# A change to a kernel

A Trainium2 kernel in Tile. Each change is traced through the code before it is run; then its result is given, and at the end why.

## The inputs

From the reference program:

~~~python
D_MODEL = 1024
BATCH = 1
SEQ = 512
DEPTH = 1
GRID_W = 64
CTX_LEN = 256
RET_HEADS = 4
RET_DK = 128
RET_DV = 128
RET_CHUNK = 128
GLA_HEADS = 4
GLA_DK = 64
GLA_DV = 128
GLA_RANK = 16
GLA_TAU = 16.0
GLA_CHUNK = 64
RET_WIDTH = RET_HEADS * RET_DV
GLA_WIDTH = GLA_HEADS * GLA_DV
D_MIX = RET_WIDTH + GLA_WIDTH
D_FF = 2816
N_MOD = 9
ROPE_BASE = 10000.0
EPS = 1e-6
IN_WIDTHS = (RET_HEADS * RET_DK, RET_HEADS * RET_DK, RET_WIDTH, RET_WIDTH,
             GLA_HEADS * GLA_DK, GLA_HEADS * GLA_DK, GLA_WIDTH, GLA_WIDTH, GLA_RANK, GLA_RANK)
IN_COLS = sum(IN_WIDTHS)
IN_SPLITS = tuple(int(v) for v in np.cumsum(IN_WIDTHS)[:-1])
N_ATTN_HEADS = 8
HEAD_DIM = 64
ATTN_WIDTH = N_ATTN_HEADS * HEAD_DIM
N_RG_BLOCKS = 8
RG_WIDTH = 512
RG_BLOCK = RG_WIDTH // N_RG_BLOCKS
MIX_WIDTH = ATTN_WIDTH + RG_WIDTH
IN_COLS_2 = 3 * ATTN_WIDTH + 2 * RG_WIDTH
DILATED_PATTERNS = ((128, 1), (512, 4), (2048, 16))
BAND_BLOCK = 64
ROPE_THETA = 10000.0
CONV_WIDTH = 4
RG_C = 8.0
def setup_inputs(seed=0):
    out = dict(first_inputs(seed))
    for name, value in second_inputs(seed + 1).items():
        if name != "x":
            out[name + "_2"] = value
    return out
def setup_inputs(seed=0):
    import zlib
    import numpy as np
    out = dict(_drawn_inputs(seed))
    spreads = {}
    factors = {'norm1_w': 5.843,
     'ret_norm_w': 6.61,
     'gla_norm_w': 6.976,
     'norm3_w': 6.271,
     'rg_a_b_2': 8.0,
     'rg_x_b_2': 8.0,
     'norm_cross_g_2': 8.0,
     'norm_mem_g_2': 6.988,
     'norm_mlp_g_2': 5.491}
    for name, (base, spread) in spreads.items():
        noise = np.random.default_rng([zlib.crc32(name.encode()), seed]).standard_normal(out[name].shape)
        drawn = base * np.exp(spread * noise) if base else spread * noise
        out[name] = jnp.asarray(drawn.astype(out[name].dtype))
    for name, factor in factors.items():
        out[name] = (out[name] * factor).astype(out[name].dtype)
    return out
~~~

## The kernel

This version passes the check below. Parts that the changes do not touch are left out, as marked.

~~~python
import heapq
import math
from contextlib import ExitStack
import numpy as np
import concourse.bass as bass
import concourse.tile as tile
from concourse import mybir
from concourse.masks import make_identity
from concourse._compat import with_exitstack
F32 = mybir.dt.float32
F32R = mybir.dt.float32r
I32 = mybir.dt.int32
U8 = mybir.dt.uint8
AF = mybir.ActivationFunctionType
ALU = mybir.AluOpType
P = 128
D = 1024
NK = D // P
NL = 512
NC = 256
DFF = 2816
NF = DFF // P
DFF2 = 4096
EPS = 1e-6
FFN1_GROUPS = (6, 6, 5, 5)
FFN2_GROUPS = (8, 7, 7)
MLP_GROUPS = (8, 8, 8, 8)
SLOTS = 60
WBUFS = 5
TAIL = 3
LEAD = 2
ALONE = 6
FIRST = 7
GROWN = 3
MOST = {"as": 2, "at": 2, "gl": 2, "gs": 4, "gx": 2, "rs": 2, "cs": 2, "ctp": 2, "rgr": 2, "rgi": 2}
LOOK = 12
LEVELS = (1, 2, 4, 8, 16, 32)
VEC = {}
_n = 0
for _name, _w in (
    ("norm1_w", 8), ("norm2_w", 8), ("norm3_w", 8), ("final_norm_w", 8),
    ("norm_mix_g_2", 8), ("norm_cross_g_2", 8), ("norm_mem_g_2", 8), ("norm_mlp_g_2", 8),
    ("norm_final_g_2", 8), ("ada_b", 72), ("ret_norm_w", 4), ("gla_norm_w", 4),
    ("gla_gate_b_f", 2), ("gla_gate_b_b", 2), ("conv_w_2", 16), ("conv_b_2", 4),
    ("rg_a_b_2", 8), ("rg_x_b_2", 8), ("rg_lambda_2", 8), ("ret_decay", 8),
# ... lines 46 to 48 left out
NVEC = _n
class View:
    def __init__(self, tile_, steps, shape, parts):
        self.tile, self.steps, self.shape, self.parts = tile_, steps, shape, parts
    def _with(self, step, probe):
        return View(self.tile, self.steps + (step,), probe.shape, self.parts)
    def _probe(self):
        return np.broadcast_to(np.int8(0), self.shape)
    def __getitem__(self, key):
        return self._with(lambda ap: ap[key], self._probe()[key])
    def rearrange(self, pattern, **sizes):
        inner = pattern.split("->")[1].replace("(", " ( ").replace(")", " ) ").split()
        n, known = self.shape[1], [sizes.get(x) for x in inner[1:]]
        rest = n // int(np.prod([x for x in known if x]))
        shape = (self.shape[0],) + tuple(x or rest for x in known)
        return self._with(lambda ap: ap.rearrange(pattern, **sizes), np.broadcast_to(np.int8(0), shape))
    def unsqueeze(self, axis):
        return self._with(lambda ap: ap.unsqueeze(axis), np.expand_dims(self._probe(), axis))
    def to_broadcast(self, shape):
        return self._with(lambda ap: ap.to_broadcast(shape), np.broadcast_to(np.int8(0), shape))
    def bitcast(self, dtype):
        return self._with(lambda ap: ap.bitcast(dtype), self._probe())
    def real(self):
        ap = self.tile.handle()
        for f in self.steps:
            ap = f(ap)
        return ap
class Planned(View):
    STRETCH = 256
    def __init__(self, make, key, dtype, shape):
        n = max(1, shape[1] // self.STRETCH) if len(shape) == 2 and key[0] != "pp" else 1
        super().__init__(self, (), tuple(shape), tuple(range(n)))
        self.make, self.key, self.dtype, self.got = make, key, dtype, None
        self.keys = (key,)
        self.writer, self.readers = [None] * n, [[] for _ in range(n)]
        self.first = self.last = None
        self.left = 0
    def __getitem__(self, key):
        v = super().__getitem__(key)
        if len(self.parts) > 1 and isinstance(key, tuple) and len(key) == 2 and isinstance(key[1], slice):
            at = range(self.shape[1])[key[1]]
            lo, hi = min(at[0], at[-1]), max(at[0], at[-1])
            v.parts = tuple(p for p in self.parts if lo < (p + 1) * self.STRETCH and hi >= p * self.STRETCH)
        return v
    def handle(self):
        if self.got is None:
            self.got = self.make()
        return self.got
class Engine:
    def __init__(self, plan, name, engine):
        self._plan, self._name, self._engine = plan, name, engine
    def __getattr__(self, method):
        def call(*args, **kwargs):
            self._plan.add(self._name, self._engine, method, args, kwargs)
        return call
TABLES = {
# ... lines 105 to 107 left out
class Plan:
    HOP = 130
    HOPS = {("PE", "ACT"): 190, ("PE", "DVE"): 190, ("DVE", "PE"): 250, ("ACT", "PE"): 250}
    CHAIN = 130
    SWITCH = 1300
    PATIENCE = 6000
    YIELD = 0.3
    TURN = 100
    STAY = 3000
    def __init__(self, tc):
        self.tc, self.ops, self.caps, self.warm, self.mark = tc, [], {}, False, 0
    def engine(self, name, engine):
        return Engine(self, name, engine)
    def tile(self, pool, shape, dtype, tag, name, bufs, spare=0, kind=None, most=0):
        self.caps[(pool.name, tag)] = bufs - spare
        t = Planned(lambda: pool.tile(shape, dtype, tag=tag, name=name, bufs=bufs), (pool.name, tag), dtype, shape)
        if most:
            t.keys += (("kind", kind),)
            self.caps[t.keys[1]] = most
        return t
# ... lines 128 to 147 left out
        tiles = {x.tile for x in ins + outs}
# ... lines 149 to 162 left out
        def cols(x):
            return int(np.prod(x.shape[1:]))
# ... lines 165 to 198 left out
        for _ in range(n):
# ... lines 200 to 220 left out
    def issue(self):
        ops, n = self.ops, len(self.ops)
        waiting = [len(o[5]) for o in ops]
        after = [[] for _ in ops]
# ... lines 225 to 350 left out
        for i in order:
# ... lines 352 to 357 left out
            for other in behind:
                self.tc.add_manual_dep(
# ... lines 360 to 362 left out
    WINDOW = 3000
@with_exitstack
def tile_two_blocks(ctx: ExitStack, tc: tile.TileContext, a: dict, out: bass.AP, dbg=None):
# ... lines 366 to 368 left out
    V, S_, G, T = (plan.engine(x, y) for x, y in (("DVE", nc.vector), ("ACT", nc.scalar), ("POOL", nc.gpsimd), ("PE", nc.tensor)))
    sync = plan.engine("SP", nc.sync)
    cp = ctx.enter_context(tc.tile_pool(name="cp", bufs=1))
    wp = ctx.enter_context(tc.tile_pool(name="wp", bufs=2))
    sp = ctx.enter_context(tc.tile_pool(name="sp", bufs=SLOTS))
    tp = ctx.enter_context(tc.tile_pool(name="tp", bufs=2))
    pp = ctx.enter_context(tc.tile_pool(name="pp", bufs=8, space=bass.MemoryType.PSUM))
    counter = [0]
    def fresh(base):
        counter[0] += 1
        return f"{base}_{counter[0]}"
    def slot(base="s"):
        return plan.tile(sp, [P, 512], F32, "s", fresh(base), SLOTS)
    def slotr(base="r"):
        return plan.tile(sp, [P, 512], F32R, "s", fresh(base), SLOTS)
    def pair(x, by=V):
        hi, lo = slotr("hi"), slotr("lo")
        split(hi, lo, x, by)
        return hi, lo
    def bank(base="p"):
        return plan.tile(pp, [P, 512], F32, "ps", fresh(base), 8, 0, base, MOST.get(base, 0))
    def wide4(base="w4"):
        return plan.tile(tp, [P, 1024], F32, "w4", fresh(base), 4)
    def small(cols, base="c", dt=F32):
        return plan.tile(cp, [P, cols], dt, fresh("t_" + base), fresh(base), 1)
    def dump(name, ap):
        if name in dbg:
            sync.dma_start(dbg[name], ap)
# ... lines 397 to 402 left out
    sync.dma_start(vec, a["vecs"])
    def col(name, i=0, n=1):
        o, w = VEC[name]
        return vec[:, o + i : o + i + n]
    def wraw(ap, cols):
        raw = plan.tile(wp, [P, 1024], F32, "wr", fresh("wr"), 6)
        sync.dma_start(raw[:, :cols], ap)
        return raw
    def wload(ap, cols=1024, by=V):
        raw = wraw(ap, cols)
        hi = plan.tile(wp, [P, 1024], F32R, "wh", fresh("wh"), WBUFS)
        lo = plan.tile(wp, [P, 1024], F32R, "wl", fresh("wl"), WBUFS)
        split(hi[:, :cols], lo[:, :cols], raw[:, :cols], by)
        return hi, lo
    def split(dst_hi, dst_lo, src, by=V):
        S_.activation(dst_hi, src, AF.Copy)
        by.tensor_tensor(dst_lo, src, dst_hi.bitcast(F32), op=ALU.subtract)
    def product(dst, x, y, start=True, stop=True):
        T.matmul(dst, x[0], y[0], start=start, stop=False)
        T.matmul(dst, x[0], y[1], start=False, stop=False)
        T.matmul(dst, x[1], y[0], start=False, stop=stop)
    def gemm(outs, lhs, rhs):
        n = len(lhs)
        for k in range(n):
            for s, o in enumerate(outs):
                T.matmul(o, lhs[k][0], rhs[s][k][0], start=(k == 0), stop=False)
                T.matmul(o, lhs[k][0], rhs[s][k][1], start=False, stop=False)
        for k in range(n):
            for s, o in enumerate(outs):
                T.matmul(o, lhs[k][1], rhs[s][k][0], start=False, stop=(k == n - 1))
    def wcols(w, n=NK, width=P):
        return [(w[0][:, k * width : (k + 1) * width], w[1][:, k * width : (k + 1) * width]) for k in range(n)]
    def wwide(ap):
        return wcols(wload(ap[:, :1024]), 4, 256) + wcols(wload(ap[:, 1024:]), 4, 256)
    def wspare(ap, width=P):
        raw, parts = wraw(ap, 1024), []
        for i in range(2):
            two = slotr("sh"), slotr("sl")
            split(*two, raw[:, 512 * i : 512 * i + 512])
            parts += wcols(two, 512 // width, width)
        return parts
    def sumsq(parts, add=True, base="ss", by=V):
        n = parts[0][0].shape[-1]
        terms = []
        for i, (x, sc) in enumerate(parts):
            q = slot(base)[:, :n]
            S_.activation(q, x, AF.Square, scale=sc)
            if add and terms and i + 1 < len(parts):
                by.tensor_tensor(terms[0], terms[0], q, op=ALU.add)
            else:
                terms.append(q)
        return terms
    def colsum(terms, dst):
        n = terms[0].shape[-1] // P
        for t in range(n):
            for i, q in enumerate(terms):
                T.matmul(dst[:, t : t + 1], q[:, t * P : (t + 1) * P], ones, start=(i == 0), stop=(i == len(terms) - 1))
    def rsqrt(m, cols):
        y = plan.tile(tp, [P, 32], F32, "rs_y", fresh("rsy"), 2)[:, :cols]
        t = plan.tile(tp, [P, 32], F32, "rs_t", fresh("rst"), 2)[:, :cols]
        V.tensor_scalar(y.bitcast(I32), m.bitcast(I32), 1, None, op0=ALU.logical_shift_right)
        V.tensor_scalar(y.bitcast(I32), y.bitcast(I32), -1, 0x5F3759DF, op0=ALU.mult, op1=ALU.add)
        for _ in range(3):
            V.tensor_mul(t, y, y)
            V.scalar_tensor_tensor(t, t, -0.5, m, op0=ALU.mult, op1=ALU.mult)
            V.scalar_tensor_tensor(y, t, 1.5, y, op0=ALU.add, op1=ALU.mult)
        return y
    def mean_eps(src, cols, scale):
        m = plan.tile(tp, [P, 32], F32, "rs_m", fresh("rsm"), 2)[:, :cols]
        V.tensor_scalar(m, src, scale, EPS, op0=ALU.mult, op1=ALU.add)
        return m
    def spread(y, n, dst):
        for t in range(n):
            T.matmul(dst[:, t * P : (t + 1) * P], y[:, t : t + 1].to_broadcast([P, P]), ident, start=True, stop=True)
    def rstd(views, by=V):
        n = views[0].shape[-1]
        st = bank("st")
        colsum(sumsq([(x, 1.0) for x in views], by=by), st)
        return rsqrt(mean_eps(st[:, : n // P], n // P, 1.0 / D), n // P)
    def rms_rstd(views, by=V):
        n = views[0].shape[-1]
        rb = bank("rb")
        spread(rstd(views, by), n // P, rb)
        return rb[:, :n]
    def factors(y, *scales):
        rb = bank("rb")
        spread(y, 4, rb)
        made = [slot("fac") for _ in scales]
        for t, sc in zip(made, scales):
            S_.activation(t, rb, AF.Copy, scale=sc)
        return made
    class Stream:
        def __init__(self, n, x):
            self.n, self.x, self.h = n, x, None
        def room(self):
            if self.n == 512:
                self.h = [(slotr("hh"), slotr("hl")) for _ in range(NK)]
            else:
                two = [slotr("h2") for _ in range(NK)]
                self.h = [(t[:, :NC], t[:, NC:]) for t in two]
    def cutp(pairs, a, b):
        if b - a == pairs[0][0].shape[-1]:
            return pairs
        return [(hi[:, a:b], lo[:, a:b]) for hi, lo in pairs]
    def fill(st, a, b, rb, gain, shift):
        for k in range(NK):
            h = slot("h")[:, : b - a]
            V.scalar_tensor_tensor(h, st.x[k][:, a:b], gain(k), rb, op0=ALU.mult, op1=ALU.mult)
            ((hi, lo),) = cutp([st.h[k]], a, b)
            S_.activation(hi, h, AF.Identity, bias=shift(k))
            V.scalar_tensor_tensor(lo, h, shift(k), hi.bitcast(F32), op0=ALU.add, op1=ALU.subtract)
    def renorm(gain, shift):
        def f(span):
            st, a, b = span
            if st.h is None or span[1] == 0:
                st.room()
            fill(st, a, b, rms_rstd([x[:, a:b] for x in st.x]), gain(st), shift(st))
        return f
    def carry(gain):
        def f(o):
            if o == 0:
                lat.room()
            hi, lo = lat.h[o]
            S_.activation(hi, lat.x[o], AF.Copy, scale=gain(o))
            V.scalar_tensor_tensor(lo, lat.x[o], gain(o), hi.bitcast(F32), op0=ALU.mult, op1=ALU.subtract)
        return f
    def tok_major(w, h, t, po):
        gemm([po], [(hh[:, t * P : (t + 1) * P], ll[:, t * P : (t + 1) * P]) for hh, ll in h], [w])
    def gemm_span(lhs, span, pairs):
        st, a, b = span
        po = bank()[:, : b - a]
        gemm([po], lhs, [cutp(pairs, a, b)])
        return po
    def project(lhs, pairs_of, update, streams, after=None, each=None, first=0):
# ... lines 537 to 551 left out
    def spans_of(streams):
        lat = streams[0]
        return [(lat, 0, 256), (lat, 256, 512), *((st, 0, st.n) for st in streams[1:])]
    def load(n, name, ap):
        per = 512 // n
        t = [slot(name) for _ in range(NK // per)]
        for k, x in enumerate(t):
            sync.dma_start(x, ap[:, per * k : per * k + per])
        return Stream(n, [t[k // per][:, (k % per) * n : (k % per + 1) * n] for k in range(NK)])
    mod = [[[small(1, "mod") for _ in range(NK)] for _ in range(2)] for c in range(2)]
    mod += [[small(NK, "mod") for _ in range(2 if c < 5 else 1)] for c in range(2, 9)]
    def ada(c, sets):
        junk = wide4("junk")
        for j in range(NK):
            w = wraw(a["ada_w"][c, j], 1024)
            for s in sets:
                V.tensor_tensor_reduce(junk, w, cond[s], 1.0, col("ada_b", NK * c + j), ALU.mult, ALU.add,
                                       accum_out=mod[c][s][:, j : j + 1])
            yield
    def ada_first(c, s, k, junk):
        w = wraw(a["ada_w"][c, k], 1024)
        V.tensor_tensor_reduce(junk, w, cond[s], 1.0, col("ada_b", NK * c + k), ALU.mult, ALU.add,
                               accum_out=mod[c][s][k])
    def gain_of(name, c, s):
        t = small(8, "gain")
        V.tensor_scalar(t, mod[c][s], 1.0, None, op0=ALU.add)
        V.tensor_mul(t, t, col(name, 0, 8))
        return lambda k: t[:, k : k + 1]
    def shift_of(c, s):
        return lambda k: mod[c][s][:, k : k + 1]
    def half_gate(c, s):
        t = small(8, "gate")
        V.tensor_scalar(t, mod[c][s], 0.5, None, op0=ALU.mult)
        return lambda k: t[:, k : k + 1]
    dp = ctx.enter_context(tc.tile_pool(name="dp", bufs=1, space=bass.MemoryType.DRAM))
    md = plan.tile(dp, [P, 4, NL], F32, "md", "md", 1)
    def memory():
        mem.room()
        for k in range(NK):
            hi, lo = mem.h[k]
            gain = col("norm_mem_g_2", k)
            S_.activation(hi, mem.x[k], AF.Copy, scale=gain)
            V.scalar_tensor_tensor(lo, mem.x[k], gain, hi.bitcast(F32), op0=ALU.mult, op1=ALU.subtract)
        ck2 = [slot("ck") for _ in range(2)]
        for u in range(4):
            po = bank()[:, :NC]
            gemm([po], wspare(a["w_ck"][u]), [mem.h])
            if u == 0:
                y = rstd(mem.x)
                rb, memf = bank("rb"), slot("fac")
                spread(y, 2, rb)
                S_.activation(memf[:, :NC], rb[:, :NC], AF.Copy)
            V.tensor_mul(ck2[u // 2][:, (u % 2) * NC : (u % 2 + 1) * NC], po, memf[:, :NC])
            yield
        cv = [slot("cv") for _ in range(2)]
        for u in range(2):
            w = wspare(a["w_cv"][u][:, :1024], 256) + wspare(a["w_cv"][u][:, 1024:], 256)
            for m in range(2):
                po = bank()[:, :256]
                tok_major(w, mem.h, m, po)
                S_.activation(cv[m][:, u * 256 : (u + 1) * 256], po, AF.Copy, scale=y[:, m : m + 1])
            yield
        for i, t in enumerate(ck2 + cv):
            sync.dma_start(md[:, i], t)
    def first_norm(st):
        rb = slot("rbs")[:, : st.n]
        S_.activation(rb, rms_rstd(st.x), AF.Copy)
        s = 0 if st is lat else 1
        junk = wide4("junk")
        st.room()
        for k in range(NK):
            gain, b = small(1, "gain"), mod[0][s][k]
            ada_first(1, s, k, junk)
            V.scalar_tensor_tensor(gain, mod[1][s][k], 1.0, col("norm1_w", k), op0=ALU.add, op1=ALU.mult)
            ada_first(0, s, k, junk)
            x = slot("xn")[:, : st.n]
            V.tensor_mul(x, st.x[k], rb)
            hi, lo = st.h[k]
            S_.activation(hi, x, AF.Identity, scale=gain, bias=b)
            S_.activation(x, x, AF.Identity, scale=gain, bias=b)
            V.tensor_sub(lo, x, hi.bitcast(F32))
            yield
    def conditions(s):
        t = wide4("cond")
        sync.dma_start(t, a["cond"][:, 1024 * s : 1024 * s + 1024])
        S_.activation(t, t, AF.Silu)
        return t
    cond = [conditions(0), None]
    lat = load(NL, "x", a["xT"])
    xt = lat.x
    mem = load(NC, "mem", a["memT"])
    early = memory()
    for _ in range(2):
        next(early)
    normal = first_norm(lat)
    sums, ups = [], []
    def begin(i, *ks):
        for k in ks:
            T.matmul(sums[i], ups[i][k][0], lat.h[k][0], start=(k == 0), stop=False)
            T.matmul(sums[i], ups[i][k][0], lat.h[k][1], start=False, stop=False)
            T.matmul(sums[i], ups[i][k][1], lat.h[k][0], start=False, stop=(k == NK - 1))
    for k in range(NK):
        next(normal)
        for i in range(len(ups)):
            begin(i, k)
        for i in range(len(ups), min(FIRST, k + 2)):
            ups.append(wcols(wload(a["ffn1_up"][i])) if i < WBUFS else wspare(a["ffn1_up"][i]))
            sums.append(bank())
            begin(i, *range(k + 1))
    for _ in early:
        pass
    ctx_ = load(NC, "ctx", a["ctxT"])
    cond[1] = conditions(1)
    def per_stream(f):
        made = {}
        def get(st):
            if st not in made:
                made[st] = f(0 if st is lat else 1)
            return made[st]
        return get
# ... lines 672 to 675 left out
        V.tensor_tensor(xa, xa, x, op=ALU.min)
        V.tensor_scalar(xa, xa, -87.0, None, op0=ALU.max)
        big = 12582912.0
        V.tensor_scalar(n, xa, 1.4426950408889634, big, op0=ALU.mult, op1=ALU.add)
# ... lines 680 to 686 left out
        V.tensor_scalar(n, n, 127.0, 8388608.0, op0=ALU.add, op1=ALU.mult)
# ... lines 688 to 690 left out
        V.tensor_scalar(z, e, 2.0, None, op0=ALU.add)
# ... lines 692 to 698 left out
        V.scalar_tensor_tensor(s, z, 2.0, s, op0=ALU.mult, op1=ALU.mult)
# ... lines 700 to 704 left out
            def finish(span, t, hi, lo, p1, p3):
                _, x, y = span
                S_.activation(t[:, x:y], p1, AF.Silu)
                V.tensor_mul(t[:, x:y], t[:, x:y], p3)
                split(hi, lo, t[:, x:y])
# ... lines 710 to 740 left out
            def update(span, o, po):
                st, x, y = span
                V.scalar_tensor_tensor(st.x[o][:, x:y], po, gate(st)(o), st.x[o][:, x:y], op0=ALU.mult, op1=ALU.add)
# ... lines 744 to 748 left out
    def ffn1_side(f):
        if f < 4:
            for _ in range(2):
                next(normal, None)
        else:
            for _ in range(4 if f < 6 else 3):
                next(rest, None)
# ... lines 756 to 763 left out
    xd = plan.tile(dp, [P, NK, NL], F32, "xd", "xd", 1)
# ... lines 765 to 771 left out
    def lead(n):
        leading[0] = n
    def fm(ap, with_ctx, evac):
        w = wcols(wload(ap))
        ps = [bank()] + ([bank()[:, :NC]] if with_ctx else [])
# ... lines 777 to 788 left out
        if with_ctx:
            evac(None, ps[1])
    def keep(dst, scale=1.0, dst_c=None):
        def f(sl, po):
            if sl is None:
                S_.activation(dst_c, po, AF.Copy)
            else:
                S_.activation(dst[:, sl], po, AF.Copy, scale=scale)
        return f
    def times(dst, factor):
        return lambda sl, po: V.tensor_mul(dst[:, sl], po, factor[:, sl])
    rank_l = slot("rankl")
# ... lines 801 to 803 left out
    gw = slot("gw")
# ... lines 805 to 809 left out
    lvl = plan.tile(sp, [P, 2048], U8, "s", "lvl", SLOTS)
# ... lines 811 to 820 left out
    for j in range(2):
        fm(a["w_gk"][j], True, keep(gk[j], 1.0, gkc[j]))
        fm(a["w_gq"][j], False, keep(gq[j], 0.125))
    def log_gate(zdir, ft, h, n, c):
        base = 32 * zdir
        pz = bank("pz")[:, :n]
# ... lines 827 to 829 left out
        S_.activation(e, pz, AF.Abs, bias=b)
        S_.activation(e, e, AF.Exp, scale=-1.0)
        S_.activation(e, e, AF.Ln, bias=1.0)
        g = slot("gg")[:, :n]
        V.tensor_scalar(g, pz, b, 0.0, op0=ALU.add, op1=ALU.min)
# ... lines 835 to 839 left out
        return c
    cum_l = [[log_gate(z, ft, rank_l, NL, slot("gc")) for z in range(2)] for ft in range(2)]
    cum_c = []
    for ft in range(2):
        c2 = slot("gcc")
        cum_c.append([log_gate(z, ft, rank_c, NC, c2[:, z * NC : (z + 1) * NC]) for z in range(2)])
    def value_units(ap, dst):
        for u in range(2):
            w = wwide(ap[u])
            for t in range(6):
                po = bank()[:, :256]
                if t < 4:
                    tok_major(w, hl_, t, po)
                else:
                    tok_major(w, hc_, t - 4, po)
                S_.activation(dst[t][:, u * 256 : (u + 1) * 256], po, AF.Copy)
    def value_pairs(ap):
        w, made = wwide(ap), []
        for t in range(6):
            po, two = bank()[:, :256], slotr("gv")
            if t < 4:
                tok_major(w, hl_, t, po)
            else:
                tok_major(w, hc_, t - 4, po)
            made.append((two[:, :256], two[:, 256:]))
            split(*made[-1], po)
        return made
    zmul = [None] * 8
    stat = plan.tile(cp, [P, 32], F32, "mstat", "mstat", 1)
    i16 = 1.0 / 16.0
    def head_out(h, o_ps, kind):
        sq = slot("osq")
        S_.activation(sq, o_ps, AF.Square)
        o = slot("o")
        S_.activation(o, o_ps, AF.Copy)
        zmul[h] = o
        return sq
    def head_stats(h, sq):
        st = bank("ost")
        colsum([sq], st)
        V.tensor_copy(stat[:, 4 * h : 4 * h + 4], st[:, :4])
    sqs = []
    for ft in range(2):
        bf, bb = cum_l[ft]
        cf, cb = cum_c[ft]
        q, k, kc = gq[ft], gk[ft], gkc[ft]
        gv = value_pairs(a["w_gv"][ft])
        fa = plan.tile(tp, [P, 6, 8], F32, "fa", fresh("fa"), 2)
        A128Q, A128K, A256Q, A256K, AXQF, AXQB = range(6)
        fc = plan.tile(tp, [P, 2, 4], F32, "fc", fresh("fc"), 2)
        V.memset(fa, 0.0)
        V.memset(fc, 0.0)
        tf, tb = bf[:, 63::64], bb[:, 0::64]
        tcf, tcb = cf[:, 63::64], cb[:, 0::64]
        for c in (0, 4):
# ... lines 895 to 897 left out
            V.tensor_copy(fa[:, A128K, c + 3 : c + 4], tb[:, c + 2 : c + 3])
        def scan(dst, src):
            n = src.shape[-1]
            V.tensor_tensor_scan(dst, onec[:, :n], src, 0.0, ALU.mult, ALU.add)
        scan(fa[:, A256Q, 5:8], tf[:, 4:7])
        scan(fa[:, A256Q, 2::-1], tb[:, 3:0:-1])
        scan(fa[:, A256K, 2::-1], tf[:, 3:0:-1])
        scan(fa[:, A256K, 5:8], tb[:, 4:7])
        scan(fa[:, AXQF, 1:8], tf[:, 0:7])
        scan(fa[:, AXQB, 6::-1], tb[:, 7:0:-1])
        scan(fc[:, 0, 2::-1], tcf[:, 3:0:-1])
        scan(fc[:, 1, 1:4], tcb[:, 0:3])
        S_.activation(fa, fa, AF.Exp, scale=i16)
        S_.activation(fc, fc, AF.Exp, scale=i16)
        def c64(x):
            return x.rearrange("p (c t) -> p c t", t=64)
        def to_edge(cum, n, edge, e):
            V.tensor_sub(c64(e), c64(cum)[:, :, edge : edge + 1].to_broadcast([P, n // 64, 64]), c64(cum))
            S_.activation(e, e, AF.Exp, scale=i16)
            return e
        def decay(cum, n):
            e = slot("dc")[:, :n]
            S_.activation(e, cum, AF.Exp, scale=i16)
            return e
        def scaled(x, e):
            V.tensor_mul(e, e, x)
            return e
        QF, QB = scaled(q, decay(bf, NL)), scaled(q, decay(bb, NL))
        KF, KB = scaled(k, to_edge(bf, NL, 63, slot("ed"))), scaled(k, to_edge(bb, NL, 0, slot("ed")))
        kx = slot("kx")
        KCF, KCB = scaled(kc, to_edge(cf, NC, 63, kx[:, :NC])), scaled(kc, to_edge(cb, NC, 0, kx[:, NC:]))
        def far(dst, src, f, c0, c1):
            V.tensor_tensor(c64(dst)[:, c0:c1], c64(src)[:, c0:c1],
                            f[:, c0:c1].unsqueeze(2).to_broadcast([P, c1 - c0, 64]), op=ALU.mult)
        Q128, K128, Q256, K256 = slot("q128"), slot("k128"), slot("q256"), slot("k256")
        for c in (0, 4):
            far(Q128, QB, fa[:, A128Q], c, c + 2)
            far(Q128, QF, fa[:, A128Q], c + 2, c + 4)
            far(K128, KF, fa[:, A128K], c, c + 2)
            far(K128, KB, fa[:, A128K], c + 2, c + 4)
        far(Q256, QB, fa[:, A256Q], 0, 4)
        far(Q256, QF, fa[:, A256Q], 4, 8)
        far(K256, KF, fa[:, A256K], 0, 4)
        far(K256, KB, fa[:, A256K], 4, 8)
        XQF, XQB = slot("xqf"), slot("xqb")
        far(XQF, QF, fa[:, AXQF], 0, 8)
        far(XQB, QB, fa[:, AXQB], 0, 8)
        far(KCF, KCF, fc[:, 0], 0, 4)
        far(KCB, KCB, fc[:, 1], 0, 4)
        over = wide4("over")
        low, high = slice(0, 64), slice(64, 128)
        for of, ob, o in ((XQF, XQB, over[:, :NL]), (KCF, KCB, over[:, NL : NL + NC])):
            sync.dma_start(o[low], of[high])
            sync.dma_start(o[high], ob[high])
            sync.dma_start(of[high], ob[low])
        ctxk, ctxq = (KCF, over[:, NL : NL + NC]), (XQF, over[:, :NL])
        pg = [[slot("pg") for _ in range(4)] for _ in range(2)]
        q2 = slot("q2")
        S_.activation(q2, q, AF.Copy, scale=2.0)
        po = [bank("go") for _ in range(2)]
        def blocks(dst, x, y, r):
            for t in range(4):
                for s in range(2):
                    c = slice(t * P + 64 * s, t * P + 64 * s + 64)
                    T.matmul(dst[64 * s : 64 * s + 64, 64 * t : 64 * t + 64], x[r, c], y[r, c], start=True, stop=True)
        pd = wide4("pd")
        halves = [slice(0, 64), slice(64, 128)]
        for t in range(4):
            both = [bank("gs") for _ in range(2)]
            tt, e0, e1 = slice(t * P, (t + 1) * P), slice(t * P, t * P + 64), slice(t * P + 64, (t + 1) * P)
            ot = slice((t ^ 1) * P, ((t ^ 1) + 1) * P)
            oh = slice(256, 512) if t < 2 else slice(0, 256)
            for x, y, rows, at, to in ((k, q2, slice(0, P), tt, tt), (KF, QF, slice(0, 64), e0, e1),
                                       (KB, QB, slice(64, P), e1, e0), (K128, Q128, slice(0, P), tt, ot),
                                       (K256, Q256, slice(0, P), tt, oh)):
                for ps, r in zip(both, halves):
                    T.matmul(ps[rows, to], x[r, at], y[r, to], start=True, stop=True)
            for hh, ps in enumerate(both):
                S_.activation(pg[hh][t], ps, AF.Copy)
        for hh, r in enumerate(halves):
            for t in range(2):
                ps = bank("gx")
                tt = slice(t * P, (t + 1) * P)
                T.matmul(ps, ctxk[hh][:, tt], ctxq[hh], start=True, stop=True)
                pc = slotr("pch"), slotr("pcl")
                split(*pc, ps)
                product(po[hh], [x[:, hh * P : (hh + 1) * P] for x in gv[4 + t]], pc, t == 0, False)
            ps = bank("gd")[:, :NC]
            blocks(ps, k, q2, r)
            S_.activation(pd[:, hh * NC : hh * NC + NC], ps, AF.Copy)
        for li, h in enumerate(LEVELS):
            def pairs(x):
                return x.rearrange("p (b s t) -> p b s t", s=2, t=h)
            nb = NL // (2 * h)
# ... lines 992 to 1002 left out
            V.tensor_mul(ka, ka, k)
            for hh in range(2):
                r = slice(64 * hh, 64 * hh + 64)
                ps = bank("gl")[:, :NC]
                blocks(ps, ka, qa, r)
                V.copy_predicated(pd[:, hh * NC : hh * NC + NC], lvl[li], ps)
        for hh in range(2):
            h = 2 * ft + hh
            for t in range(4):
                for s in range(2):
                    rows, c = slice(64 * s, 64 * s + 64), slice(hh * NC + 64 * t, hh * NC + 64 * t + 64)
                    G.tensor_copy(pg[hh][t][rows, t * P + 64 * s : t * P + 64 * s + 64], pd[rows, c])
                product(po[hh], [x[:, hh * P : (hh + 1) * P] for x in gv[t]], pair(pg[hh][t], (V, G)[t % 2]), False, t == 3)
            sqs.append((4 + h, head_out(4 + h, po[hh], 1)))
        if ft == 1:
            for x in sqs:
                head_stats(*x)
    rv = [slot("rv") for _ in range(6)]
    rq = [slot("rq") for _ in range(4)]
    rk = [slot("rk") for _ in range(4)]
    rkc2 = [slot("rkc") for _ in range(2)]
    rkc = [rkc2[i // 2][:, (i % 2) * NC : (i % 2 + 1) * NC] for i in range(4)]
    rqp, rkp, rkcp = [None] * 4, [None] * 4, []
    gcos, gsin = slot("gcos"), slot("gsin")
    sync.dma_start(gcos, a["grid_cos"])
    sync.dma_start(gsin, a["grid_sin"])
    def swapped(t):
        s = slot("sw")
        for b in range(4):
            c = b ^ 1
            sync.dma_start(s[32 * b : 32 * b + 32], t[32 * c : 32 * c + 32])
        return s
    def rotated(dst, t, cos, sin):
        s = swapped(t)
        V.tensor_mul(s, s, sin)
        V.tensor_mul(t, t, cos)
        V.tensor_add(dst, s, t)
# ... lines 1040 to 1052 left out
    for t in range(6):
        mu = plan.tile(tp, [P, 4], F32, "mu", fresh("mu"), 2)
        v3 = rv[t].rearrange("p (h e) -> p h e", e=P)
        V.tensor_reduce(mu, v3, axis=mybir.AxisListType.X, op=ALU.add)
        V.tensor_scalar(mu, mu, -1.0 / P, None, op0=ALU.mult)
        V.tensor_tensor(v3, v3, mu.unsqueeze(2).to_broadcast([P, 4, P]), op=ALU.add)
# ... lines 1059 to 1061 left out
    V.tensor_scalar(twice, ident, 1.0, None, op0=ALU.add)
# ... lines 1063 to 1067 left out
    for h in range(4):
# ... lines 1069 to 1078 left out
        po = bank("ro")
        for t in range(6):
            ps = bank("rs")
            pr = slot("pr")
            if t < 4:
                product(ps, [x[:, t * P : (t + 1) * P] for x in rkp[h]], rqp[h])
                V.tensor_mul(pr, ps, m[:, (3 - t) * P : (3 - t) * P + 512])
            else:
                c = t - 4
                at = (h % 2) * NC + c * P
                product(ps, [x[:, at : at + P] for x in rkcp[h // 2]], rqp[h])
                V.tensor_mul(pr, ps, mc[:, (1 - c) * P : (1 - c) * P + 512])
            product(po, [x[:, h * P : (h + 1) * P] for x in rvp[t]], pair(pr, V), t == 0, t == 5)
        head_stats(h, head_out(h, po, 0))
    for h in range(8):
        dump(f"o_{h}", zmul[h])
    for h in range(8):
        def ev_gate(sl, pl):
            g = slot("gt")
            S_.activation(g, pl, AF.Silu)
            c = col("ret_norm_w", h) if h < 4 else col("gla_norm_w", h - 4)
            V.scalar_tensor_tensor(zmul[h], zmul[h], c, g, op0=ALU.mult, op1=ALU.mult)
        fm(a["w_rg"][h] if h < 4 else a["w_gg"][h - 4], False, ev_gate)
    y = rsqrt(mean_eps(stat, 32, 1.0 / P), 32)
    mix = []
    for h in range(8):
        rb = bank("orb")
        spread(y[:, 4 * h : 4 * h + 4], 4, rb)
        V.tensor_mul(zmul[h], zmul[h], rb)
        mix.append(pair(zmul[h]))
    def projection(name, pairs, gate, after=None, each=None, nk=NK, first=0):
        def update(span, o, po):
            _, x, y = span
            xs = lat.x[o][:, x:y]
            if gate is None:
                V.tensor_add(xs, po, xs)
            else:
                V.scalar_tensor_tensor(xs, po, gate(o), xs, op0=ALU.mult, op1=ALU.add)
        project(lambda o: wcols(wload(a[name][o], nk * P), nk), lambda st: pairs, update, [lat], after, each, first)
# ... lines 1118 to 1140 left out
    xd2 = plan.tile(dp, [P, NK, NL], F32, "xd2", "xd2", 1)
# ... lines 1142 to 1153 left out
    V.tensor_scalar(ang, ang, invf, None, op0=ALU.mult)
# ... lines 1155 to 1172 left out
    V.scalar_tensor_tensor(psin, psin, sgn, mix1, op0=ALU.mult, op1=ALU.mult)
# ... lines 1174 to 1181 left out
        def parts(w, scale, name):
            x, hi, lo = slot(name + "t"), slotr(name + "h"), slotr(name + "l")
            fm(w, False, lambda _, pl: S_.activation(x, pl, AF.Copy, scale=scale))
            rotated(x, x, pcos, psin)
            S_.activation(hi, x, AF.Copy)
            V.tensor_sub(lo, x, hi.bitcast(F32))
            return hi, slotr(name + "s"), lo
# ... lines 1189 to 1195 left out
        for one, two in ((h0, h1), (lo, slotr("akm"))):
# ... lines 1197 to 1206 left out
    V.tensor_scalar(sp4, sp4, 4.0, None, op0=ALU.mult)
    uc = [None] * 4
    def convolve(i):
        ub = wide4("ub")
        V.memset(ub[:, 0:2], 0.0)
        V.memset(ub[:, 514:515], 0.0)
        fm(a["w2_u"][i], False, times(ub[:, 2:514], mix1))
        uc[i] = slot("uc")
        V.tensor_scalar(uc[i], ub[:, 0:512], col("conv_w_2", i), col("conv_b_2", i), op0=ALU.mult, op1=ALU.add)
        for w in range(1, 4):
            V.scalar_tensor_tensor(uc[i], ub[:, w : w + 512], col("conv_w_2", 4 * w + i), uc[i],
                                   op0=ALU.mult, op1=ALU.add)
    mix = [None] * 8
    def attend(hp):
        pt = []
        for hh in range(2):
            for i in range(4):
# ... lines 1224 to 1228 left out
                mx = plan.tile(tp, [P, 1], F32, "mx", fresh("mx"), 4)
                dn = plan.tile(tp, [P, 1], F32, "dn", fresh("dn"), 4)
# ... lines 1231 to 1242 left out
        po = bank("ao")
# ... lines 1244 to 1255 left out
        made = []
# ... lines 1257 to 1287 left out
    def gated(i):
        gy = slot("gy")
        fm(a["w2_y"][i], False, times(gy, mix1))
        S_.activation(gy, gy, AF.Gelu_apprx_tanh)
        V.tensor_mul(gy, gy, rec[i])
        dump(f"rec_{i}", gy)
        mix[4 + i] = pair(gy)
    def values():
        for u in range(2):
            w = wwide(a["w2_v"][u])
            for t in range(4):
                po = bank()[:, :256]
                tok_major(w, lat.h, t, po)
                S_.activation(av[t][:, u * 256 : (u + 1) * 256], po, AF.Copy, scale=mixf[:, t : t + 1])
# ... lines 1302 to 1325 left out
        w, po = wcols(wload(a["w2_out"][o])), bank()
# ... lines 1327 to 1330 left out
    for o, (w, po) in enumerate(begun):
# ... lines 1332 to 1346 left out
    for h in range(4):
        pt = []
        for i in range(4):
            ps = bank("cs")[:, :NC]
            T.matmul(ps, cq[h][:, i * P : (i + 1) * P], ck[h], start=True, stop=True)
            mx = plan.tile(tp, [P, 1], F32, "mx", fresh("mx"), 4)
            dn = plan.tile(tp, [P, 1], F32, "dn", fresh("dn"), 4)
# ... lines 1354 to 1364 left out
        po = bank("co")
# ... lines 1366 to 1375 left out
    def last_norm(span):
        _, x, y = span
        rb = rms_rstd([t[:, x:y] for t in lat.x])
        for k in range(NK):
            o = slot("out")[:, : y - x]
            V.scalar_tensor_tensor(o, lat.x[k][:, x:y], col("norm_final_g_2", k), rb, op0=ALU.mult, op1=ALU.mult)
            sync.dma_start(out[:, k, x:y], o)
# ... lines 1383 to 1388 left out
            def ev_m(sl, pl):
                V.scalar_tensor_tensor(t, pl, 0.0, mlpf, op0=ALU.max, op1=ALU.mult)
                S_.activation(t, t, AF.Square)
                split(*pr, t)
            fm(a["mlp_up"][f], False, ev_m)
            hid.append(pr)
        def update(span, o, po):
            _, x, y = span
            V.tensor_add(lat.x[o][:, x:y], po, lat.x[o][:, x:y])
# ... lines 1398 to 1400 left out
    plan.issue()
def _units(w):
    k, m = w.shape
    t = w.reshape(k // P, P, m // P, P)
    return np.ascontiguousarray(t.transpose(2, 1, 0, 3)).reshape(m // P, P, k)
def _wide(w, width=256):
    k, m = w.shape
    t = w.reshape(k // P, P, m // width, width)
    return np.ascontiguousarray(t.transpose(2, 1, 0, 3)).reshape(m // width, P, (k // P) * width)
def _cols(v):
    return v.reshape(-1, P).T
def _fm(x):
    n, f = x.shape
    return np.ascontiguousarray(x.T.reshape(f // P, P, n).transpose(1, 0, 2))
def _constants():
# ... lines 1416 to 1421 left out
    row, colm = (i // 64).astype(f32), (i % 64).astype(f32)
# ... lines 1423 to 1440 left out
    lc = np.where(cnt > 0, np.log(np.maximum(cnt, 1).astype(np.float64)), -1e30).astype(f32)
    c["log_count"] = np.ascontiguousarray(lc.reshape(4, P, NL).transpose(1, 0, 2))
    return c
def _arrange(inputs):
# ... lines 1445 to 1449 left out
    def put(name, v):
        o, w = VEC[name]
        vecs[:, o : o + w] = v
    for name in ("norm1_w", "norm2_w", "norm3_w", "final_norm_w", "norm_mix_g_2", "norm_cross_g_2", "norm_mem_g_2",
                 "norm_mlp_g_2", "norm_final_g_2", "ada_b", "ret_norm_w", "gla_norm_w", "gla_gate_b_f",
                 "gla_gate_b_b", "conv_w_2", "conv_b_2", "rg_a_b_2", "rg_x_b_2", "rg_lambda_2"):
        put(name, _cols(g[name]))
    put("ret_decay", np.concatenate([g["ret_decay_f"][0], g["ret_decay_b"][0]])[None, :])
    r["cond"] = np.ascontiguousarray(np.broadcast_to(np.concatenate([g["c"][0], g["c_ctx"]])[None, :], (P, 2 * D)))
    r["vecs"] = vecs
    r["positions"] = np.ascontiguousarray(np.broadcast_to(g["positions_2"].reshape(1, NL), (P, NL)))
    w = g["ada_w"][0].reshape(D, 9, D)
    r["ada_w"] = np.ascontiguousarray(w.transpose(1, 2, 0)).reshape(9, NK, P, D)
    def ffn(pre, w1, w3, w2, groups):
        if w3 is not None:
            r[pre + "_up"] = np.ascontiguousarray(
                np.stack([_units(w1), _units(w3)], axis=1)).reshape(2 * NF, P, D)
        else:
            r[pre + "_up"] = _units(w1)
        f0 = 0
        for i, F in enumerate(groups):
            r[f"{pre}_dn{i}"] = _units(w2[f0 * P : (f0 + F) * P])
            f0 += F
    ffn("ffn1", g["ffn1_w1"][0], g["ffn1_w3"][0], g["ffn1_w2"][0], FFN1_GROUPS)
    ffn("ffn2", g["ffn2_w1"][0], g["ffn2_w3"][0], g["ffn2_w2"][0], FFN2_GROUPS)
    ffn("mlp", g["w_mlp_in_2"][0], None, g["w_mlp_out_2"][0], MLP_GROUPS)
    w = g["w_in"][0]
    r["w_rq"], r["w_rk"] = _units(w[:, 0:512]), _units(w[:, 512:1024])
    r["w_rv"], r["w_rg"] = _wide(w[:, 1024:1536]), _units(w[:, 1536:2048])
    r["w_gq"], r["w_gk"] = _units(w[:, 2048:2304]), _units(w[:, 2304:2560])
# ... lines 1480 to 1483 left out
    gw = np.zeros((48, 256), f32)
# ... lines 1485 to 1496 left out
        for kind, name in enumerate(("rg_a_w_2", "rg_x_w_2")):
# ... lines 1498 to 1503 left out
def kernel(**inputs):
# ... lines 1505 to 1511 left out
    for name, v in arrays.items():
        v = np.ascontiguousarray(v)
        feed[f"in_{name}_dram"] = v
        aps[name] = nc.dram_tensor(f"in_{name}_dram", v.shape, _mybir.dt.from_np(v.dtype), kind="ExternalInput").ap()
    out = nc.dram_tensor("out_0_dram", (P, NK, NL), _mybir.dt.float32, kind="ExternalOutput").ap()
# ... lines 1517 to 1522 left out
~~~

## The check

Each version is built for the chip and then run in the instruction-level simulator with its race detector on. The run must end, and the outputs must be finite and agree with the reference within bounds. A version can fail by a data race, a semaphore race, a deadlock, NaN or inf, wrong values, a read of memory that it has not written, or a refusal by the build. The simulator fills memory that was never written with NaN and refuses most reads of bytes that still belong to an earlier tile. Tile gives a tile its slot at its first write; tiles of one tag take their slots in the order in which the code first writes them, while other ready work may be reordered; a deadlock over slots is found when the kernel is built. The race detector takes semaphore waits and drains, with what follows from them, as order. Queue order serves between TensorE's matmuls and transposes, except in the row-tile case below; on another engine it does not order a compute instruction's write after an earlier compute instruction's read, whatever the distance. It also counts as data races, when nothing orders them, two engines on one PSUM bank and 32-partition quadrant, reads included; two matmuls from different row tiles of one tiling mode into one bank and quadrant; and two Pool instructions in which different Q7 cores both read or both write the same 16 partitions, the cores being counted from each operand's start partition. A wait on an engine's compute instruction covers its earlier compute instructions. Most reads of SBUF or PSUM bytes last written under another tensor's name are refused, padding included.

## Change 1, to the kernel above

~~~diff
--- before.py
+++ after.py
@@ -30,9 +30,9 @@
 TAIL = 3
 LEAD = 2
 ALONE = 6
-FIRST = 7
+FIRST = 6
 GROWN = 3
-MOST = {"as": 2, "at": 2, "gl": 2, "gs": 4, "gx": 2, "rs": 2, "cs": 2, "ctp": 2, "rgr": 2, "rgi": 2}
+MOST = {"am": 1, "as": 2, "at": 2, "gl": 2, "gs": 4, "gx": 2, "rs": 2, "cs": 2, "ctp": 2, "rgr": 2, "rgi": 2}
 LOOK = 12
 LEVELS = (1, 2, 4, 8, 16, 32)
 VEC = {}
@@ -558,7 +558,8 @@
         for k, x in enumerate(t):
             sync.dma_start(x, ap[:, per * k : per * k + per])
         return Stream(n, [t[k // per][:, (k % per) * n : (k % per + 1) * n] for k in range(NK)])
-    mod = [[[small(1, "mod") for _ in range(NK)] for _ in range(2)] for c in range(2)]
+    both = [small(2, "mod") for _ in range(NK)]
+    mod = [[[t[:, s : s + 1] for t in both] for s in range(2)], [[small(1, "mod") for _ in range(NK)] for _ in range(2)]]
     mod += [[small(NK, "mod") for _ in range(2 if c < 5 else 1)] for c in range(2, 9)]
     def ada(c, sets):
         junk = wide4("junk")
@@ -572,6 +573,11 @@
         w = wraw(a["ada_w"][c, k], 1024)
         V.tensor_tensor_reduce(junk, w, cond[s], 1.0, col("ada_b", NK * c + k), ALU.mult, ALU.add,
                                accum_out=mod[c][s][k])
+    def ada_shift(k):
+        w, po = wraw(a["ada_k"][k], 1024), bank("am")[:, :2]
+        for i in range(NK):
+            T.matmul(po, w[:, i * P : (i + 1) * P], condk[:, 2 * i : 2 * i + 2], start=(i == 0), stop=(i == NK - 1))
+        V.tensor_scalar(both[k], po, col("ada_b", k), None, op0=ALU.add)
     def gain_of(name, c, s):
         t = small(8, "gain")
         V.tensor_scalar(t, mod[c][s], 1.0, None, op0=ALU.add)
@@ -623,7 +629,8 @@
             gain, b = small(1, "gain"), mod[0][s][k]
             ada_first(1, s, k, junk)
             V.scalar_tensor_tensor(gain, mod[1][s][k], 1.0, col("norm1_w", k), op0=ALU.add, op1=ALU.mult)
-            ada_first(0, s, k, junk)
+            if s == 0:
+                ada_shift(k)
             x = slot("xn")[:, : st.n]
             V.tensor_mul(x, st.x[k], rb)
             hi, lo = st.h[k]
@@ -636,13 +643,16 @@
         sync.dma_start(t, a["cond"][:, 1024 * s : 1024 * s + 1024])
         S_.activation(t, t, AF.Silu)
         return t
-    cond = [conditions(0), None]
     lat = load(NL, "x", a["xT"])
     xt = lat.x
     mem = load(NC, "mem", a["memT"])
     early = memory()
     for _ in range(2):
         next(early)
+    cond = [conditions(0), None]
+    condk = small(2 * NK, "condk")
+    sync.dma_start(condk, a["cond_k"])
+    S_.activation(condk, condk, AF.Silu)
     normal = first_norm(lat)
     sums, ups = [], []
     def begin(i, *ks):
@@ -855,6 +865,8 @@
                 S_.activation(dst[t][:, u * 256 : (u + 1) * 256], po, AF.Copy)
     def value_pairs(ap):
         w, made = wwide(ap), []
+        full = [slot("gvf") for _ in range(2)]
+        full = [full[t // 2][:, (t % 2) * 256 : (t % 2 + 1) * 256] for t in range(4)]
         for t in range(6):
             po, two = bank()[:, :256], slotr("gv")
             if t < 4:
@@ -862,8 +874,12 @@
             else:
                 tok_major(w, hc_, t - 4, po)
             made.append((two[:, :256], two[:, 256:]))
+            if t < 4:
+                S_.activation(full[t], po, AF.Copy)
             split(*made[-1], po)
-        return made
+        return made, full
+    none = small(64, "none")
+    V.memset(none, 0.0)
     zmul = [None] * 8
     stat = plan.tile(cp, [P, 32], F32, "mstat", "mstat", 1)
     i16 = 1.0 / 16.0
@@ -883,7 +899,7 @@
         bf, bb = cum_l[ft]
         cf, cb = cum_c[ft]
         q, k, kc = gq[ft], gk[ft], gkc[ft]
-        gv = value_pairs(a["w_gv"][ft])
+        gv, gvf = value_pairs(a["w_gv"][ft])
         fa = plan.tile(tp, [P, 6, 8], F32, "fa", fresh("fa"), 2)
         A128Q, A128K, A256Q, A256K, AXQF, AXQB = range(6)
         fc = plan.tile(tp, [P, 2, 4], F32, "fc", fresh("fc"), 2)
@@ -951,7 +967,6 @@
             sync.dma_start(o[high], ob[high])
             sync.dma_start(of[high], ob[low])
         ctxk, ctxq = (KCF, over[:, NL : NL + NC]), (XQF, over[:, :NL])
-        pg = [[slot("pg") for _ in range(4)] for _ in range(2)]
         q2 = slot("q2")
         S_.activation(q2, q, AF.Copy, scale=2.0)
         po = [bank("go") for _ in range(2)]
@@ -962,18 +977,6 @@
                     T.matmul(dst[64 * s : 64 * s + 64, 64 * t : 64 * t + 64], x[r, c], y[r, c], start=True, stop=True)
         pd = wide4("pd")
         halves = [slice(0, 64), slice(64, 128)]
-        for t in range(4):
-            both = [bank("gs") for _ in range(2)]
-            tt, e0, e1 = slice(t * P, (t + 1) * P), slice(t * P, t * P + 64), slice(t * P + 64, (t + 1) * P)
-            ot = slice((t ^ 1) * P, ((t ^ 1) + 1) * P)
-            oh = slice(256, 512) if t < 2 else slice(0, 256)
-            for x, y, rows, at, to in ((k, q2, slice(0, P), tt, tt), (KF, QF, slice(0, 64), e0, e1),
-                                       (KB, QB, slice(64, P), e1, e0), (K128, Q128, slice(0, P), tt, ot),
-                                       (K256, Q256, slice(0, P), tt, oh)):
-                for ps, r in zip(both, halves):
-                    T.matmul(ps[rows, to], x[r, at], y[r, to], start=True, stop=True)
-            for hh, ps in enumerate(both):
-                S_.activation(pg[hh][t], ps, AF.Copy)
         for hh, r in enumerate(halves):
             for t in range(2):
                 ps = bank("gx")
@@ -982,6 +985,23 @@
                 pc = slotr("pch"), slotr("pcl")
                 split(*pc, ps)
                 product(po[hh], [x[:, hh * P : (hh + 1) * P] for x in gv[4 + t]], pc, t == 0, False)
+        for t in range(4):
+            both = [bank("gs") for _ in range(2)]
+            tt, e0, e1 = slice(t * P, (t + 1) * P), slice(t * P, t * P + 64), slice(t * P + 64, (t + 1) * P)
+            ot = slice((t ^ 1) * P, ((t ^ 1) + 1) * P)
+            oh = slice(256, 512) if t < 2 else slice(0, 256)
+            no = slice(0, 64)
+            for x, y, rows, at, by, to in (
+                    (none, none, halves[0], no, no, e0), (none, none, halves[1], no, no, e1),
+                    (KF, QF, halves[0], e0, e1, e1), (KB, QB, halves[1], e1, e0, e0),
+                    (K128, Q128, slice(0, P), tt, ot, ot), (K256, Q256, slice(0, P), tt, oh, oh)):
+                for ps, r in zip(both, halves):
+                    T.matmul(ps[rows, to], x[r, at], y[r, by], start=True, stop=True)
+            for hh, ps in enumerate(both):
+                two = slotr("sgh"), slotr("sgl")
+                split(*two, ps)
+                product(po[hh], [x[:, hh * P : (hh + 1) * P] for x in gv[t]], two, False, False)
+        for hh, r in enumerate(halves):
             ps = bank("gd")[:, :NC]
             blocks(ps, k, q2, r)
             S_.activation(pd[:, hh * NC : hh * NC + NC], ps, AF.Copy)
@@ -1009,10 +1029,10 @@
         for hh in range(2):
             h = 2 * ft + hh
             for t in range(4):
-                for s in range(2):
-                    rows, c = slice(64 * s, 64 * s + 64), slice(hh * NC + 64 * t, hh * NC + 64 * t + 64)
-                    G.tensor_copy(pg[hh][t][rows, t * P + 64 * s : t * P + 64 * s + 64], pd[rows, c])
-                product(po[hh], [x[:, hh * P : (hh + 1) * P] for x in gv[t]], pair(pg[hh][t], (V, G)[t % 2]), False, t == 3)
+                for s, rows in enumerate(halves):
+                    at = t * P + 64 * s
+                    T.matmul(po[hh][:, at : at + 64], gvf[t][rows, hh * P : (hh + 1) * P],
+                             pd[rows, hh * NC + 64 * t : hh * NC + 64 * t + 64], start=False, stop=True)
             sqs.append((4 + h, head_out(4 + h, po[hh], 1)))
         if ft == 1:
             for x in sqs:
@@ -1456,6 +1476,8 @@
         put(name, _cols(g[name]))
     put("ret_decay", np.concatenate([g["ret_decay_f"][0], g["ret_decay_b"][0]])[None, :])
     r["cond"] = np.ascontiguousarray(np.broadcast_to(np.concatenate([g["c"][0], g["c_ctx"]])[None, :], (P, 2 * D)))
+    r["cond_k"] = np.ascontiguousarray(np.stack([_cols(g["c"][0]), _cols(g["c_ctx"])], axis=2).reshape(P, 2 * NK))
+    r["ada_k"] = _units(g["ada_w"][0][:, :D])
     r["vecs"] = vecs
     r["positions"] = np.ascontiguousarray(np.broadcast_to(g["positions_2"].reshape(1, NL), (P, NL)))
     w = g["ada_w"][0].reshape(D, 9, D)
~~~

### Trace

1. The hunks, in diff order.
- `FIRST` goes from 7 to 6. `MOST` gains `"am": 1`, a cap on banks of kind "am" under tag "ps".
- `mod[0][s][k]` becomes column `s` of `both[k]`, a [128, 2] tile in `cp`.
- New `ada_shift(k)`: one "wr" tile, one "am" bank, eight matmuls and one VectorE add into `both[k]`.
- `first_norm` calls `ada_shift(k)` only for `s == 0` and drops `ada_first(0, s, k, junk)`.
- `conditions(0)` moves after two `next(early)` calls. `condk` [128, 16] is loaded and passed through Silu.
- `value_pairs` adds two "s" slots `full`, written by ScalarE from `po`. `none` [128, 64] is zeroed.
- `pg` is removed. The "gs" loop moves after the "gx" loop, gains zero matmuls, and feeds `product` into `po[hh]`.
- The "gd" part gets its own `hh` loop.
- The Pool copies and the last `product` give way to eight matmuls per head into `po[hh]`.
- `_arrange` adds `cond_k` and `ada_k`.

2. Layouts of `ada_shift`. `_units(w)` gives `[m // P, P, k]` with element `[o, p, i*128 + j] = w[i*128 + p, o*128 + j]`. So `w[:, i * P : (i + 1) * P]` is an lhsT with input features on partitions and output features of block k on columns. `_cols` gives [128, 8]. Stacking on axis 2 gives [128, 8, 2], so column `2*i + s` holds condition s at feature `i*128 + p`. Trip i=0 reads columns 0:2 and trip i=7 reads 14:16, inside 16. The output [128, 2] is the shift for both streams. `col("ada_b", k)` equals the old `NK * c + k` at c=0. Values agree with the old reduce.

3. Who writes the context shift? `ada_shift` writes `both[k]` whole, both columns, during the latent `first_norm`. That generator advances eight times in `for k in range(NK): next(normal)`, before `ctx_ = load(NC, "ctx", ...)`. The context pass reads `mod[0][1][k]` later, under the same tile. `condk` is loaded and activated before `normal = first_norm(lat)`. Every read has an earlier writer.

4. Does the name `both` get rebound under `ada_shift`? `both = [bank("gs") for _ in range(2)]` sits in the same function scope, and `ada_shift` reads `both` when called. All eight calls are recorded in the startup loop, well before the `ft` loop rebinds it. `mod` holds its views from construction. The rebinding comes too late to matter.

5. PSUM banks at startup. `min(FIRST, k + 2)` opens 2 `sums` banks at k=0, 3 at k=1, and 6 from k=4 on. All stay open to `stop=(k == NK - 1)`. Six held banks plus one "am" make 7 of 8. The old code held 7 with one left over. `rms_rstd` banks are evacuated into `rbs` before the k loop. One bank stays free for the rest of `memory()`.

6. Accumulation in "am": `start=(i == 0)` opens the group in its own bank. VectorE reads it as a single PSUM input with an SBUF pointer scalar, which is legal. All eight matmuls use partitions 0-127, a single row tile.

7. `full`. Index `t // 2` and half `t % 2` give slot 0 columns 0:256 at t=0, slot 0 columns 256:512 at t=1, and slot 1 columns 256:512 at t=3. Each is written before `gvf[t]` is read. ScalarE's copy and the `split` (ScalarE, then VectorE) read one bank from two engines, and Tile serializes such pairs within a tile. Slot pressure drops: eight `pg` slots go, two `full` slots come.

8. Coverage of a "gs" bank, at t=0. `none` writes rows 0:64 at columns 0:64 and rows 64:128 at columns 64:128. `KF, QF` write rows 0:64 at 64:128 and `KB, QB` rows 64:128 at 0:64. `ot` is 128:256 and `oh` is 256:512. At t=3: `tt` is 384:512, `ot` 256:384, `oh` 0:256. All 512 columns are written on 128 partitions. Each matmul has `start=True`, which clears bits and leaves data. `both[0]` takes only `r = 0:64` operands and `both[1]` only `64:128`, so each bank sees one row tile. `split(*two, ps)` reads written bytes only.

9. Values of the diagonal blocks. Before, `pg` held `pd` blocks on the diagonal. Now the diagonal is zero in "gs" and is added separately. `blocks` stores keys of chunk (t, s) on partitions `64*s` onward and queries at columns `64*t`. The new matmul contracts over those same partitions of `gvf[t]` and lands at query columns `t*128 + 64*s`. For hh=1, t=3, s=1, `pd` columns are 448:512 and `at` is 448. The bits of `po[hh]` were set over all columns by the "gx" product with `t == 0` as start, so `start=False` adds. The Trainium skill, "PSUM — Partial Sum Buffer", states that the last-matmul flag has no observable effect, so repeated `stop=True` changes nothing on the chip. The arithmetic matches.

10. Row tiles of the new final matmuls. The lines are `for s, rows in enumerate(halves):` and `T.matmul(po[hh][:, at : at + 64], gvf[t][rows, hh * P : (hh + 1) * P], pd[rows, ...], start=False, stop=True)`.
- s=0: operands on partitions 0:64, K=64, M=128, output columns 0:64 of `po[0]`, all four quadrants.
- s=1: operands on partitions 64:128, same tile shape, output columns 64:128 of the same bank and quadrants.
- The pattern alternates for t=0 to 3, eight matmuls per bank.

The Trainium skill, "TensorE: Matmul & The Clock Gate", says the row position follows the operands' start partition and that matmuls in distinct row groups run concurrently. These are two row tiles, rows 0 and 64, of one tiling mode.

11. Does anything order s=0 before s=1? Both are TensorE instructions and have queue order, which the check does not accept across row tiles. Their columns are disjoint, so no data dependency links them. Waits on `pd` and `gvf` are waits on VectorE and ScalarE producers. Those producers never read the output of the s=0 matmul, so no chain passes through it. Tile gives two TensorE instructions in one bank queue order only. The Trainium skill, "PSUM — Partial Sum Buffer", reports a collision error for writes from different row tiles of one mode into one bank and quadrant. The removed `product` used full 128-partition operands and had no such pair. `add` and `issue` are partly left out; the printed lines hold no wait between these matmuls. The first conflict is ft=0, hh=0, t=0.

12. Removed waits. The Pool copies into `pg` go, with their readers. `pd` is now read by TensorE after the `copy_predicated` writes, a cross-engine dependency on one tile that Tile guards with a semaphore.

13. Remaining places. `none` is memset before the `ft` loop. `blocks` keeps one `r` per bank. In the moved loops `go` holds 2 banks and `gs` at most 4, within 8. SBUF growth is a few small tiles. `conditions(0)` still precedes its first use in `ada_first`.

14. Weighing. Layouts, coverage, bank counts and values hold. The one fault stands in steps 10 and 11: matmuls from row tiles 0 and 64 write one bank and quadrant of `po[hh]` with only queue order between them, on every schedule. A slot deadlock or build refusal is possible but no printed line shows one. The forecast is a data race on PSUM.

Verdict before the run: it fails with a data race (chance of passing: 17 in 100).

### Result

The version failed with a data race.

~~~text
PsumBankConflict: PSUM bank conflict (core 0): PE WRITE(go_1112_6447) and the earlier PE WRITE(go_1112_6447) both use PSUM bank 4, partitions 0-31, and nothing orders them: the earlier instruction is PE instruction #4275 and engine PE is only synchronized with PE instructions through #4248. PSUM collision: two Tensor Engine matmuls from different row tiles (stationary operands at SBUF partitions 0 and 64, tiling mode 64x128) write the same PSUM bank quadrant (partitions 0-127 and 0-127) without ordering. The PE array runs different row tiles of one tiling mode concurrently; on trn2 this is NRT error 1004 (PSUM_COLLISION) at 4 or more fp32 columns per matmul and silently wrong sums at 1-2 columns.
Prior Instruction I-7074 :  PE Matmult out=[dt.float32@go_1112_6447_set:[[512, 128], [1, 64]]] in=[dt.float32@pd_1114_6403_set:[[1024, 64], [1, 64]], dt.float32@gvf_1083_6171_set:[[512, 64], [1, 128]]] start_tensor_calc=False stop_tensor_calc=True tile_size=(64, 128) tile_position=(0, 0) 
Current Instruction I-7075 :  PE Matmult out=[dt.float32@go_1112_6447_set+64:[[512, 128], [1, 64]]] in=[dt.float32@pd_1114_6403_set+65536:[[1024, 64], [1, 64]], dt.float32@gvf_1083_6171_set+32768:[[512, 64], [1, 128]]] start_tensor_calc=False stop_tensor_calc=True tile_size=(64, 128) tile_position=(64, 0) 
~~~

## Trying a fix

Steps 10 and 11 found this: I-7074 and I-7075 are the `s` = 0 and 1 matmuls at `t` = 0, row tiles 0 and 64, into `go_1112_6447`, bank 4. Contracting all 128 partitions, with `gvf` zeroed outside half `s`, leaves one row tile without another bank.

~~~diff
--- before.py
+++ after.py
@@ -866,6 +866,8 @@
     def value_pairs(ap):
         w, made = wwide(ap), []
-        full = [slot("gvf") for _ in range(2)]
-        full = [full[t // 2][:, (t % 2) * 256 : (t % 2 + 1) * 256] for t in range(4)]
+        raw = [[slot("gvf") for _ in range(2)] for _ in range(2)]
+        for x in raw[0] + raw[1]:
+            V.memset(x, 0.0)
+        full = [[raw[s][t // 2][:, (t % 2) * 256 : (t % 2 + 1) * 256] for t in range(4)] for s in range(2)]
         for t in range(6):
             po, two = bank()[:, :256], slotr("gv")
@@ -876,5 +878,7 @@
             made.append((two[:, :256], two[:, 256:]))
             if t < 4:
-                S_.activation(full[t], po, AF.Copy)
+                for s in range(2):
+                    rows = slice(64 * s, 64 * s + 64)
+                    S_.activation(full[s][t][rows], po[rows], AF.Copy)
             split(*made[-1], po)
         return made, full
@@ -1030,8 +1034,8 @@
             h = 2 * ft + hh
             for t in range(4):
-                for s, rows in enumerate(halves):
+                for s in range(2):
                     at = t * P + 64 * s
-                    T.matmul(po[hh][:, at : at + 64], gvf[t][rows, hh * P : (hh + 1) * P],
-                             pd[rows, hh * NC + 64 * t : hh * NC + 64 * t + 64], start=False, stop=True)
+                    T.matmul(po[hh][:, at : at + 64], gvf[s][t][:, hh * P : (hh + 1) * P],
+                             pd[:, hh * NC + 64 * t : hh * NC + 64 * t + 64], start=False, stop=True)
             sqs.append((4 + h, head_out(4 + h, po[hh], 1)))
         if ft == 1:
~~~

Every matmul into `po[hh]` now starts at partition 0 with 128 rows, so no two row tiles meet there. The zero half contributes nothing, as `pd` is written whole and finite. Each `value_pairs` call takes four `gvf` slots instead of two, still fewer than the eight removed `pg` slots. What remains is a slot deadlock in the changed schedule, or a second fault that the stopped run hid; both look less likely than a pass. Chance of passing: 80 in 100.

The patched version stopped with an error in the simulator.

~~~text
RuntimeError: I-7076: start=False matmul into go_1114_6465 outside an open accumulation group in that PSUM bank (none started, already stopped, or the data belongs to another group): missing start=True?
~~~

### A second try, on top of the first

The row-tile conflict is gone, and an accumulation fault that it hid now shows. `go_1114_6465` is a `po[hh]` bank: the `gx` product opens its group at `t == 0`, and the `gs` products keep it open. The change then gave all eight 64-column matmuls of a head `start=False, stop=True`. The first of them closes the group, so the next lands in a closed one; I-7076 is likely that next matmul. Step 9 held repeated `stop=True` harmless on the chip, but the simulator follows the group. The removed code closed once, at `t == 3`, over all 512 columns. The repair keeps the eight open and closes the bank with one whole-width matmul of zero weights against `pd`, which needs no new tile and adds exact zeros.

~~~diff
--- before.py
+++ after.py
@@ -1037,5 +1037,6 @@
                     at = t * P + 64 * s
                     T.matmul(po[hh][:, at : at + 64], gvf[s][t][:, hh * P : (hh + 1) * P],
-                             pd[:, hh * NC + 64 * t : hh * NC + 64 * t + 64], start=False, stop=True)
+                             pd[:, hh * NC + 64 * t : hh * NC + 64 * t + 64], start=False, stop=False)
+            T.matmul(po[hh], none[:, 0:1].to_broadcast([P, P]), pd[:, :NL], start=False, stop=True)
             sqs.append((4 + h, head_out(4 + h, po[hh], 1)))
         if ft == 1:
~~~

Each `po[hh]` now has one start, in the `gx` product, and one stop, after all eight block matmuls, spanning its 512 columns and 128 partitions. The broadcast zero operand has the form that `spread` already uses, and `pd[:, :NL]` is written and finite by then. No slot or bank is added. A wrong value or a conflict later in the run may still be hidden, but the block arithmetic holds, so a pass is likely. Chance of passing: 84 in 100.

The patched version passed the check.

The run confirms that zeroed halves plus one closing matmul pass the check (not run on a chip). Whether moving the stop alone would do is not proven. "`pd` is written whole" is too much: only columns 0:512 of its 1024 are written. The patch cures the row-tile fault. The second try only meets the simulator's group rule: its extra matmul adds zeros, and step 9 notes that the stop flag has no effect on a chip. The patch gives up the overlap of row groups, and head 0's close now waits for head 1's columns of `pd`. No other printed place needs mending.

## Why change 1 failed

The page named in step 11 forbids unsynchronized writes from different row tiles of one tiling mode to one bank and quadrant; disjoint columns do not help. Before the change, full 128-partition products protected `po[hh]`. A chip would be harmed too: that page reports error 1004 at 4 or more fp32 columns, and these matmuls write 64. Second rule, the simulator's: a `start=False` matmul like these needs an open accumulation group.

The trace in hindsight. Steps 10 and 11 decided it. Step 14's "The one fault" is false: a second one stood behind it, the repeated `stop=True`, which step 9 weighed for the chip but not for the simulator. Step 5 gives only a lower bound: "One bank stays free for the rest of `memory()`". Two `next(early)` calls run u=0 and u=1; the rest is recorded in `for _ in early`, after the last `ada_shift`, so in recorded order the "am" bank is free as well, which makes two; the issued order rests on left-out lines. Step 11 rested partly on the left-out `add` and `issue`; the first message confirms that nothing ordered the two matmuls. The build refusal and slot deadlock left open in step 14 did not occur, in the patched version either.

To carry over. When a change adds matmuls whose operands are partition slices such as `0:64` and `64:128`, list the destination bank of each row tile. With no wait between them, two row tiles of one tiling mode writing the same bank and quadrant can collide even on disjoint columns, and TensorE queue order does not separate them. Then check, for the simulator, that no `start=False` matmul follows a stop of its accumulation group.
